# A change to a kernel

A Trainium2 kernel in raw Bass. Each change is traced through the code before it is run; then its result is given, and at the end why.

## The inputs

From the reference program:

~~~python
D_MODEL = 1024
BATCH = 1
SEQ = 512
DEPTH = 2
CHUNK = 64
HEAD_DIM = 64
CONV_WIDTH = 4
ROPE_THETA = 10000.0
EPS = 1e-6
N_BRANCH = 4
LRU_WIDTH = D_MODEL
LRU_BLOCKS = D_MODEL // HEAD_DIM
LRU_BLOCK = LRU_WIDTH // LRU_BLOCKS
LRU_C = 8.0
SSD_WIDTH = D_MODEL
SSD_HEAD_DIM = 64
SSD_HEADS = SSD_WIDTH // SSD_HEAD_DIM
SSD_GROUPS = 2
SSD_STATE = 128
SSD_CONV_CH = SSD_WIDTH + 2 * SSD_GROUPS * SSD_STATE
SWA_HEADS = D_MODEL // HEAD_DIM
SWA_KV_HEADS = 4
SWA_WIDTH = SWA_HEADS * HEAD_DIM
SWA_KV_WIDTH = SWA_KV_HEADS * HEAD_DIM
WINDOW = 128
WINDOW_CHUNKS = WINDOW // CHUNK
DIFF_HEADS = D_MODEL // (2 * HEAD_DIM)
DIFF_WIDTH = DIFF_HEADS * 2 * HEAD_DIM
Q_BLOCK = 128
IN_SIZES = (LRU_WIDTH, LRU_WIDTH,
            SSD_WIDTH, SSD_CONV_CH, SSD_HEADS,
            SWA_WIDTH, SWA_KV_WIDTH, SWA_KV_WIDTH, SWA_WIDTH,
            DIFF_WIDTH, DIFF_WIDTH, DIFF_WIDTH, DIFF_WIDTH,
            N_BRANCH * D_MODEL)
D_IN = sum(IN_SIZES)
~~~

The reference program's inputs, by name, type and shape:

~~~text
x: float32 [1, 512, 1024]
pre_norm_g: float32 [2, 1024]
w_in: float32 [2, 1024, 15376]
b_merge: float32 [2, 4096]
lru_conv_w: float32 [2, 4, 1024]
lru_conv_b: float32 [2, 1024]
lru_w_r: float32 [2, 16, 64, 64]
lru_b_r: float32 [2, 1024]
lru_w_i: float32 [2, 16, 64, 64]
lru_b_i: float32 [2, 1024]
lru_lambda: float32 [2, 1024]
ssd_conv_w: float32 [2, 4, 1536]
ssd_conv_b: float32 [2, 1536]
ssd_dt_bias: float32 [2, 16]
ssd_a_log: float32 [2, 16]
ssd_d: float32 [2, 16]
ssd_norm_g: float32 [2, 1024]
swa_sinks: float32 [2, 16]
diff_lq1: float32 [2, 64]
diff_lk1: float32 [2, 64]
diff_lq2: float32 [2, 64]
diff_lk2: float32 [2, 64]
diff_norm_g: float32 [2, 128]
w_branch: float32 [2, 4, 1024, 1024]
w_out: float32 [2, 1024, 1024]
post_norm_g: float32 [2, 1024]
~~~

## The kernel

This version passes the check below. Parts that the changes do not touch are left out, as marked.

~~~python
import math
from contextlib import ExitStack
import numpy as np
import concourse.bass as bass
from concourse import mybir
F32 = mybir.dt.float32
F16 = mybir.dt.float16
BF16 = mybir.dt.bfloat16
ACT = mybir.ActivationFunctionType
ALU = mybir.AluOpType
AX = mybir.AxisListType.X
P = 128
D = 1024
S = 512
L = 2
KT = D // P
ST = S // P
HD = 64
# ... lines 19 to 31 left out
PANELS = []
# ... lines 33 to 54 left out
SLOT = {(k, i): p for p, (k, i, _, _) in enumerate(PANELS)}
# ... lines 56 to 61 left out
ROTATED = ("kc", "qc", "qd", "kd")
# ... lines 63 to 65 left out
SWA0 = SLOT[("qc", 0)] + 3
# ... lines 67 to 72 left out
SCAN_SLOT = {(SLOT[("vc", 0)] if _j == 3 else SLOT[("ga", _j)] + 2): _j for _j in range(4)}
# ... lines 74 to 81 left out
PER_LAYER = {
# ... lines 83 to 85 left out
    "fin_ss": 4, "fin_sum": 4, "first_cols": 2, "first_hi": 2, "first_in": 16, "first_lo": 2, "first_par": 3,
    "first_turned": 1, "gate_ready": 32, "h_hi": 16, "h_lo": 16, "hi_done": 79, "lam_e": 2, "lo_done": 79,
    "load0": 624, "lru_a2": 8, "lru_beta": 4, "lru_bw": 8, "lru_gates": 8, "lru_par": 1, "lru_v": 8, "lru_vv": 8,
    "lru_w": 8, "lru_ww": 8, "lru_y": 8, "m_acc": 24, "m_hi": 8, "m_lo": 8, "out_sq": 8, "pool_chain": 8,
    "post_in": 16, "pre_ss": 4, "rope_dma": 832, "rope_done": 13, "rope_hi": 26, "rope_lo": 26, "rope_sin": 13,
# ... lines 91 to 97 stand in the diff
def at(name, n, layer):
    return (layer - (name in ENTERED_BY_PARTS)) * PER_LAYER[name] + n
def product_steps(p):
# ... lines 101 to 131 left out
A_G, A_BM, A_CW, A_CB, A_BR, A_BI, A_LAM, A_N = 0, 8, 40, 72, 80, 88, 96, 104
B_CW, B_CB, B_NG, B_DG, B_N = 0, 48, 60, 68, 69
R_DTB, R_AL, R_D, R_SINK, R_LQ, R_LI, R_N = 0, 16, 32, 48, 64, 320, 322
def program(nc, x, w_in, w_branch, w_out, w_r, w_i, cols_a, cols_b, rows, post_g, consts, out):
    ctx = ExitStack()
    with ctx:
# ... lines 138 to 141 left out
        M = sb("M", [P, 8, S])
        ys = sb("ys", [P, 2, 4096])
        X = sb("X", [P, 11264])
        Y = sb("Y", [P, 8416])
# ... lines 146 to 152 left out
        halfA = sb("halfA", [P, A_N])
# ... lines 154 to 158 left out
        PS = ctx.enter_context(nc.psum_tensor("PS", [P, 8, 512], F32))
# ... lines 160 to 164 left out
        Y_HI = [half(0, 0), half(1, 0)]
        Y_LO = [half(0, 1), half(1, 1)]
        cbuf, rbuf, wbuf, abuf = (M[:, 2 * i:2 * i + 2, :] for i in range(4))
        lru_mem = ys[:, 1, :].rearrange("p (t s) -> p t s", s=S)
        vbuf, gbuf, hbuf = (lru_mem[:, 2 * i:2 * i + 2, :] for i in range(3))
# ... lines 170 to 186 left out
        kloD = [stacked(Y[:, 6144 + 1024 * b:7168 + 1024 * b]) for b in range(2)]
        rhi, rlo = (T[:, a:a + 512].bitcast(F16).rearrange("p (u s) -> p u s", u=2) for a in (512, 0))
        vD = [X[:, 6144 + 1024 * b:7168 + 1024 * b].bitcast(F16).rearrange("p (h c n) -> p h c n", h=2, c=ST) for b in range(2)]
        rraw, rswap, rcos = (X[:, 8192 + 1024 * b:9216 + 1024 * b].rearrange("p (u s) -> p u s", u=2) for b in range(3))
        kC, kloC = stacked(Y[:, 0:1024]), stacked(Y[:, 1024:2048])
        vC, vE = (Y[:, a:a + 1024].bitcast(F16).rearrange("p (h c n) -> p h c n", h=2, c=ST) for a in (2048, 7168))
# ... lines 193 to 199 stand in the diff
        est = Y[:, 4096:5120].rearrange("p (j l) -> p j l", j=8)
        xdt, xw, state, yt = (Y[:, 5120 + 512 * i:5632 + 512 * i].rearrange("p (j n) -> p j n", j=8) for i in range(4))
        gm = Y[:, 7168:7296]
        dtv, dta, cs, ecs, dend, cdec = (Y[:, 7296 + 64 * i:7360 + 64 * i].rearrange("p (c j) -> p c j", c=ST) for i in range(6))
        spw = Y[:, 7680:8400].rearrange("p (i n) -> p i n", n=72)
        ea = Y[:, 8400:8416]
        inter = Y[:, 7680:8192].rearrange("p (j n) -> p j n", j=8)
        csT = Y[0:HD, 7680:7808]
# ... lines 208 to 232 left out
        nsink, nsp8 = small[:, 125:133], small[:, 133:141]
        tapsA, tapsB = taps[:, 0:32], taps[:, 32:80]
        gss, grin = small[:, 92:96], small[:, 96:100]
# ... lines 236 to 242 stand in the diff
                 "lru_vv", "lru_ww", "lru_beta", "lru_bw", "lru_y", "y_hi", "y_lo", "conv_tanh", "conv_silu",
                 "xt_done", "xt_read", "rope_dma", "rope_sin", "rope_done", "rope_hi", "rope_lo", "rope_stack",
                 "ssd_x", "ssd_g", "ssd_exp", "ssd_mt", "ssd_y", "ssd_read", "ssd_out", "ssd_st",
                 "ssd_ss", "ssd_norm", "norm_in", "yb_hi", "yb_lo", "yb_in", "sw_vE", "sw_s", "sw_m", "sw_e", "sw_n", "sw_hi",
                 "sw_lo", "sw_turned", "vc_hi", "sw_o", "sw_y", "lam_e", "df_s", "df_m", "df_e", "df_a", "df_hi", "df_lo", "df_turned0", "df_turned1", "vd_hi", "df_o", "df_or",
                 "df_sq", "df_n", "df_nT", "df_y", "m_acc", "m_hi", "m_lo", "out_sq", "fin_sum", "fin_ss", "x_new",
# ... lines 249 to 268 left out
        def load_columns(sp, of_layer):
            sp.dma_start(rowsA, cols_a[of_layer:of_layer + 1].rearrange("a r p -> (a r) p")).then_inc(s["cols_in"], 16)
# ... lines 271 to 296 left out
        def start_scalar(act, layer):
            act.wait_ge(s["first_in"], at("first_in", 16, layer))
            act.activation(wsp[:, 0, 0], stage[:, 0], ACT.Copy, scale=WS).then_inc(s["first_hi"], 1)
            act.wait_ge(s["step_in"], at("step_in", 16, layer))
            act.activation(dtws[:, 0], dtw, ACT.Copy, scale=WS).then_inc(s["first_hi"], 1)
        def second_scalar(act, layer):
            act.wait_ge(s["second_in"], at("second_in", 16, layer))
            act.activation(wsp[:, 1, 0], stage[:, 1], ACT.Copy, scale=WS).then_inc(s["hi_done"], 1)
# ... lines 305 to 308 left out
        def start_vector(dve, layer):
            dve.wait_ge(s["first_hi"], at("first_hi", 1, layer))
            low_half(dve, wsp[:, 0], stage[:, 0]).then_inc(s["first_lo"], 1)
            dve.wait_ge(s["first_hi"], at("first_hi", 2, layer))
            low_half(dve, dtws, dtw).then_inc(s["first_lo"], 1)
        def start_parameters(dve, layer):
            dve.wait_ge(s["first_cols"], at("first_cols", 2, layer))
            dve.tensor_scalar(halfA[:, :], colA[:, :], 0.5, None, ALU.mult).then_inc(s["first_par"], 1)
            dve.tensor_scalar(tapsA, colA[:, A_CW:A_CW + 32], IWS, None, ALU.mult).then_inc(s["first_par"], 1)
            dve.tensor_scalar(tapsB, colB[:, B_CW:B_CW + 48], IWS, None, ALU.mult).then_inc(s["first_par"], 1)
# ... lines 319 to 321 left out
        def turned_hi(act, layer, last):
            for k in range(KT):
                act.wait_ge(s["xn_T"], at("xn_T", KT * last + k + 1, layer))
# ... lines 325 to 335 left out
        def _(sp):
# ... lines 337 to 345 left out
            sp.dma_start(Y[:, 0:K_N - K_KEPT], consts[:, K_KEPT:K_N]).then_inc(s["masks_in"], 16)
            sp.dma_start(K[:, K_COS:K_KEPT], consts[:, K_COS:K_KEPT]).then_inc(s["tables_in"], 16)
            def one_layer(layer, nxt):
                def load_panel(n):
                    if n == NS:
                        sp.wait_ge(s["first_lo"], at("first_lo", 1, layer))
# ... lines 352 to 363 stand in the diff
                        sp.wait_ge(s["rows_out"], at("rows_out", 16, layer))
                        sp.wait_ge(s["lru_gates"], at("lru_gates", 8, layer))
                    if q == 1:
                        sp.wait_ge(s["lru_y"], at("lru_y", 8, layer))
# ... lines 368 to 394 left out
                def turn_normed(g):
# ... lines 396 to 398 left out
                    for h, y in enumerate((Y_HI[1], Y_LO[1])):
                        sp.dma_start_transpose(y[:, 4 * g:4 * g + 4, :].rearrange("p t (c n) -> p (t c) n", n=P), turned_z[g][h])\
                            .then_inc(s["yb_in"], 16)
                for p in range(2, NP):
                    load_panel(p)
                    if p == ROWS_OUT_AT:
                        sp.wait_ge(s["cs_rows"], at("cs_rows", 1, layer))
                        load_norm(0)
# ... lines 407 to 416 stand in the diff
                            sp.wait_ge(s["sw_s"], at("sw_s", 2 * (i - 1), layer))
                        for t, (own, other) in enumerate(((slice(0, HD), slice(HD, P)), (slice(HD, P), slice(0, HD)))):
                            if kind == "kc":
# ... lines 420 to 422 left out
                            elif kind == "qc":
# ... lines 424 to 436 left out
                    if PANELS[p - 2][0] in ROTATED:
                        sp.wait_ge(s["act_free"], at("act_free", act_frees(2 * (p - 2) + 1), layer))
                        if rope_index(p - 2) > 0:
                            sp.wait_ge(s["rope_done"], at("rope_done", rope_index(p - 2), layer))
# ... lines 441 to 443 left out
                sp.dma_start(pg, post_g[layer:layer + 1].rearrange("a b n -> (a b) n").to_broadcast([P, D]))\
                    .then_inc(s["post_in"], 16)
# ... lines 446 to 449 left out
                else:
                    for q in range(ST):
                        for u in range(2):
                            sp.wait_ge(s["x_new"], at("x_new", 2 * q + u + 1, layer))
                            sp.dma_start(out[0, q * P:q * P + P, S * u:S * u + S], xres[:, q, S * u:S * u + S]).then_inc(s["stored"], 16)
                    sp.wait_ge(s["stored"], 32 * ST)
# ... lines 456 to 458 left out
        def _(pe):
            pe.wait_ge(s["consts_in"], 16)
            start_tensor(pe, 0)
            def one_layer(layer, nxt):
                def mm(o, a, b, start, stop):
                    return pe.matmul(o, a, b, start=start, stop=stop, skip_group_check=True)
# ... lines 465 to 539 left out
                    last.then_inc(s["tile_done"], 1)
# ... lines 541 to 598 left out
                def between(p):
                    if p == 0:
                        pe.wait_ge(s["first_lo"], at("first_lo", 2, layer))
# ... lines 602 to 608 left out
                    if p == SUMS_IN:
# ... lines 610 to 615 left out
                        mm(PS[0:HD, 7, 0:P], d, tri, True, True).then_inc(s["cs_done"], 1)
# ... lines 617 to 629 left out
                def local_out(p):
                    if SWA0 + 2 <= p < SWA0 + 10:
                        for e in range(2):
                            n = 2 * (p - 2 - SWA0) + e
                            j, i = divmod(n, 4)
                            if n == 0:
                                pe.wait_ge(s["sw_vE"], at("sw_vE", 3, layer))
                            if e == 0:
                                pe.wait_ge(s["sw_turned"], at("sw_turned", 16 * (n // 2 + 1), layer))
                                if n >= 2:
                                    pe.wait_ge(s["sw_y"], at("sw_y", n // 2, layer))
                            for c in range(2):
                                for k, (h, hp) in enumerate(((0, 0), (1, 0), (0, 1))):
                                    keys = (vC if c else vE)[:, h, i, HD * j:HD * j + HD]
                                    for t in range(2):
                                        o = PS[HD * t:HD * t + HD, 6 + e, 0:PW].rearrange("p (u n) -> p u n", u=2)[:, :, HD * c:HD * c + HD]
                                        exps = sPT[(n // 2) % 2][:, hp, e].rearrange("p (g n) -> p g n", n=P)[:, 2 * c:2 * c + 2, HD * t:HD * t + HD]
                                        last = mm(o, keys, exps, k == 0, k == 2)
                        last.then_inc(s["sw_o"], 1)
                def gates(p):
                    if p > 0 and PANELS[p - 1][0] == "ga":
# ... lines 651 to 664 stand in the diff
                        for u in range(2):
                            n = [8, 0, 2, 4, 6].index(i) * 2 + u
                            pe.wait_ge(s["conv_silu"], at("conv_silu", conv_tiles(SLOT[("conv", i)]) - 8 + 1 + u, layer))
# ... lines 668 to 706 left out
                def turn(of, k):
                    if k == 0:
                        pe.wait_ge(s["xn_ready"], at("xn_ready", 3, of))
                        pe.wait_ge(s["first_cols"], at("first_cols", 2, of))
                    if k >= 4:
                        pe.wait_ge(s["h_lo"], at("h_lo", k - 3, of))
                    for q in range(3):
                        last = pe.transpose(turned_at(k, 0)[:, P * q:P * q + P], Mseq[:, q, k * P:k * P + P], ident)
                    last.then_inc(s["xn_T"], 1)
# ... lines 716 to 756 left out
                        last.then_inc(s["tile_done"], 1)
# ... lines 758 to 784 left out
                    part_product(0, 0, late).then_inc(s["tile_done"], 1)
                    part_product(0, 1, late).then_inc(s["tile_done"], 1)
                    between(0)
                    part_product(1, 0, late).then_inc(s["tile_done"], 1)
# ... lines 789 to 798 left out
        def _(act):
# ... lines 800 to 821 left out
            def one_layer(layer, nxt):
                def link(ins):
                    chain[0] += 1
                    ins.then_inc(s["act_chain"], 1)
                    act.wait_ge(s["act_chain"], chain[0])
# ... lines 827 to 831 left out
                        act.wait_ge(s["tile_done"], at("tile_done", 2 * (p - NB + 1), layer))
                    act.activation(split_part(p, 0), stage[:, n % NS], ACT.Copy, scale=WS).then_inc(s["hi_done"], 1)
                def copy(o, i, scale=1.0):
                    return act.activation(o, i, ACT.Copy, scale=scale)
                def evacuate(p, u):
# ... lines 837 to 839 left out
                    act.wait_ge(s["tile_done"], at("tile_done", tile + 1, layer))
# ... lines 841 to 849 left out
                    elif kind in ("xa", "conv"):
# ... lines 851 to 855 left out
                        if kind == "xa":
                            t = 2 * i + u
                            tap, bias = tapsA[:, 24 + t:25 + t], colA[:, A_CB + t:A_CB + t + 1]
                        else:
                            t = i + u
                            tap, bias = tapsB[:, 36 + t:37 + t], colB[:, B_CB + t:B_CB + t + 1]
                        if p == 0:
                            act.wait_ge(s["first_par"], at("first_par", 3, layer))
                        act.activation(cbuf[:, u, :], bank, ACT.Identity, scale=tap, bias=bias).then_inc(s["conv_first"], 1)
                    elif kind in ROTATED:
# ... lines 866 to 872 left out
                        copy(rraw[:, u, :], bank, IWS if kind in ("kc", "kd") else IWS / 8).then_inc(s["act_free"], 1)
                    elif kind == "vd":
                        if i >= 2:
                            act.wait_ge(s["df_o"], at("df_o", 8 * (i - 1), layer))
                        copy(vD[i % 2][:, 0, 2 * u:2 * u + 2, :].rearrange("p c n -> p (c n)"), bank, IWS).then_inc(s["vd_hi"], 1)
                    elif kind == "vc":
                        copy(vC[:, 0, 2 * u:2 * u + 2, :].rearrange("p c n -> p (c n)"), bank, IWS).then_inc(s["vc_hi"], 1)
                    elif kind == "out":
                        square = 3072 + S * (2 * i + u)
                        act.activation(Y[:, square:square + S], bank, ACT.Square, accum_out=part[:, i, u:u + 1]).then_inc(s["out_sq"], 1)
# ... lines 883 to 885 left out
                def decays(p):
                    if p in SSD_SLOT:
# ... lines 888 to 891 left out
                        act.activation(est, seg[q % 2], ACT.Exp, scale=-1.0).then_inc(s["ssd_exp"], 1)
                    if p in SSD_END:
                        square(SSD_END[p], ST - 1)
                        act.activation(gss, gss, ACT.Sqrt, scale=1.0 / (512 * P * P), bias=eps).then_inc(s["ssd_ss"], 1)
                def exponentials(p):
                    if DIFF0 <= p < DIFF0 + 16:
                        for e in range(2):
# ... lines 899 to 906 left out
                            act.activation(dsum[:, e], dsum[:, e], ACT.Copy, scale=1.0 / PV_SCALE).then_inc(s["df_e"], 1)
                def local_hi(p):
                    if SWA0 <= p < SWA0 + 8:
                        k = p - SWA0
                        act.wait_ge(s["sw_n"], at("sw_n", k + 1, layer))
                        if k >= 1:
# ... lines 913 to 937 stand in the diff
                            n = conv_tiles(p - 1) + u
                            act.wait_ge(s["dve_free"], at("dve_free", dve_frees(2 * (p - 1) + u), layer))
                            if n - 8 >= 2:
                                act.wait_ge(s["conv_silu"], at("conv_silu", n - 8 - 1, layer))
                            act.activation(rbuf[:, u, :], cbuf[:, u, :], ACT.Tanh, scale=0.5).then_inc(s["conv_tanh"], 1)
                    if SWA0 <= p < SWA0 + 8:
                        k = p - SWA0
# ... lines 945 to 974 left out
                def middle(p):
                    if p - 1 in DIFF_END:
                        h2 = DIFF_END[p - 1]
                        for u in range(2):
                            act.wait_ge(s["df_y"], at("df_y", 2 * h2 + u + 1, layer))
                            if h2 == 0 and u == 0:
                                act.wait_ge(s["tile_done"], at("tile_done", 2 * (SLOT[("br", 7)] + 1), layer))
                            copy(Y_HI[1][:, 2 * h2 + u, :], dy[:, u, :]).then_inc(s["y_hi"], 1)
                    if p in TURN_OF:
                        i = TURN_OF[p]
                        for u in range(2):
# ... lines 986 to 988 left out
                            if i == 8:
                                copy(Bseq[:, :, P * u:P * u + P], src).then_inc(s["xt_read"], 1)
                            else:
                                t = (i + u) % 4
                                copy(xs[i // 4][:, :, P * t:P * t + P], src, 0.5).then_inc(s["xt_read"], 1)
                    if p in SSD_END:
# ... lines 995 to 998 left out
                        copy(by_columns(turned_z[g][0]), z[g].rearrange("p c (t n) -> p t c n", n=P)).then_inc(s["yb_hi"], 1)
                def differences_hi(p):
                    if DIFF0 <= p < DIFF0 + 16:
                        for e in range(2):
# ... lines 1003 to 1007 left out
                            copy(dH[:, e, 0:nk], dE[:, e, 0, 0:nk]).then_inc(s["df_hi"], 1)
                def value_out(p):
                    if p in DIFF_END:
                        act.wait_ge(s["df_nT"], at("df_nT", 2 * DIFF_END[p] + 2, layer))
                    if DIFF0 < p <= DIFF0 + 16:
                        for e in range(2):
                            n = 2 * (p - 1 - DIFF0) + e
                            act.wait_ge(s["df_o"], at("df_o", n + 1, layer))
                            copy(dO[:, n % 8, :], PS[:, 5 + 2 * e, 0:P], 1.0 / PV_SCALE)
                            if n >= 2:
# ... lines 1018 to 1024 stand in the diff
                        h2 = DIFF_END[p + 1]
                        act.wait_ge(s["df_or"], at("df_or", 8 * h2 + 8, layer))
                        act.activation(dss[:, h2 % 2], dss[:, h2 % 2], ACT.Sqrt, scale=1.0 / P, bias=eps).then_inc(s["df_sq"], 1)
                        act.activation(small[:, 100:101], eps, ACT.Exp)
                def rotated_hi(p):
                    kind, i = PANELS[p - 1][0:2]
                    n = rope_index(p - 1)
                    act.wait_ge(s["rope_done"], at("rope_done", n + 1, layer))
                    if kind == "qc":
                        if i == 0:
                            act.wait_ge(s["ssd_norm"], at("ssd_norm", 2, layer))
                        act.wait_ge(s["rope_stack"], at("rope_stack", stacked_after(n - 1), layer))
                        copy(rhi, rcos).then_inc(s["rope_hi"], 2)
                        return
                    dst = {"kc": kC, "qd": qD[i % 2], "kd": kD[i % 2]}[kind]
                    if kind in ("qd", "kd") and i >= 2:
                        act.wait_ge(s["df_s"], at("df_s", 8 * (i - 1), layer))
                    for t in range(2):
                        copy(dst[HD * t:HD * t + HD, t], rcos[HD * t:HD * t + HD]).then_inc(s["rope_hi"], 1)
                def falls(q):
# ... lines 1045 to 1048 left out
                    for j in range(8):
                        last = act.activation(seg[q % 2][:, j, :], seg[q % 2][:, j, :], ACT.Relu, scale=-1.0,
                                              bias=cs[:, c, 8 * g + j:8 * g + j + 1])
                    last.then_inc(s["ssd_fall"], 1)
                def after(p):
# ... lines 1054 to 1057 left out
                    if SWA0 + 2 <= p < SWA0 + 10:
                        k = p - 2 - SWA0
                        j, i = divmod(2 * k, 4)
                        act.wait_ge(s["sw_y"], at("sw_y", k + 1, layer))
                        if k == 0:
                            act.wait_ge(s["tile_done"], at("tile_done", 2 * (SLOT[("br", 3)] + 1), layer))
                        copy(Y_HI[0][:, 2 * j:2 * j + 2, i * P:i * P + PW], sy).then_inc(s["y_hi"], 1)
                    if PANELS[p][0] == "br" and PANELS[p][1] >= 12:
                        i = PANELS[p][1] - 12
                        for u in range(2):
                            act.wait_ge(s["m_acc"], at("m_acc", 16 + 2 * i + u + 1, layer))
                            if i == 0 and u == 0:
                                act.wait_ge(s["tile_done"], at("tile_done", 2 * (SLOT[("br", 11)] + 1), layer))
                            copy(Y_HI[0][:, 2 * i + u, :], M[:, 2 * i + u, :], 1.0 / P).then_inc(s["m_hi"], 1)
                for p in range(NP):
                    decays(p)
                    exponentials(p)
                    if p > 0:
                        for n in splits_in(p):
# ... lines 1077 to 1082 stand in the diff
                        evacuate(p, 1)
                        for n in splits_in(p):
                            split_hi(n)
# ... lines 1086 to 1094 left out
                    if p >= OUT0:
                        q = p - OUT0
                        act.wait_ge(s["fin_sum"], at("fin_sum", q + 1, layer))
                        act.activation(ss[:, q:q + 1], ss[:, q:q + 1], ACT.Sqrt, scale=1.0 / D, bias=eps64).then_inc(s["fin_ss"], 1)
                        if nxt:
                            act.wait_ge(s["x_new"], at("x_new", q + 1, layer))
                            link(act.activation(ys[:, 1, D * q:D * q + D], xres[:, q, :], ACT.Square, accum_out=nss[:, q:q + 1]))
                            act.activation(nss[:, q:q + 1], nss[:, q:q + 1], ACT.Sqrt, scale=1.0 / D, bias=eps).then_inc(s["pre_ss"], 1)
# ... lines 1103 to 1112 left out
        def _(dve):
            def scale_x(q):
# ... lines 1115 to 1117 left out
                dve.tensor_scalar(Mseq[:, q, :], xres[:, q, :], nrin[:, q:q + 1], None, ALU.mult).then_inc(s["xn_ready"], 1)
# ... lines 1119 to 1124 left out
            low_half(dve, wsp[:, 0], stage[:, 0]).then_inc(s["first_lo"], 1)
# ... lines 1126 to 1130 left out
            low_half(dve, dtws, dtw).then_inc(s["first_lo"], 1)
# ... lines 1132 to 1134 left out
            dve.tensor_copy(masks[:, :], Y[:, 0:3 * P]).then_inc(s["tables_cast"], 1)
            chain = [0]
            def one_layer(layer, nxt):
                def link(ins):
                    chain[0] += 1
                    ins.then_inc(s["dve_chain"], 1)
                    dve.wait_ge(s["dve_chain"], chain[0])
# ... lines 1142 to 1149 left out
                def convolve(u, bank, taps, col, step):
                    for k in (2, 1):
                        link(stt(cbuf[:, u, 3 - k:S], bank[:, 0:S - 3 + k], taps[:, col + step * k:col + step * k + 1], cbuf[:, u, 3 - k:S],
                                 ALU.mult, ALU.add))
                    stt(cbuf[:, u, 3:S], bank[:, 0:S - 3], taps[:, col:col + 1], cbuf[:, u, 3:S], ALU.mult, ALU.add).then_inc(s["dve_free"], 1)
                def evacuate(p, u):
                    kind, i, _, _ = PANELS[p]
                    tile = 2 * p + u
                    bank = PS[:, tile % 4]
# ... lines 1159 to 1164 stand in the diff
                            g, b = G[:, u].rearrange("p (c n) -> p c n", c=2), bank.rearrange("p (c n) -> p c n", c=2)
                        else:
                            if kind == "gc" and i >= 3 and u == 0:
                                dve.wait_ge(s["sw_y"], at("sw_y", 2 * (i - 2), layer))
# ... lines 1169 to 1181 left out
                    elif kind == "br":
                        dve.wait_ge(s["act_free"], at("act_free", act_frees(tile - 2), layer))
                        dve.wait_ge(s["tile_done"], at("tile_done", tile + 1, layer))
# ... lines 1185 to 1192 left out
                    if u == 1 and kind in ROTATED:
# ... lines 1194 to 1197 left out
                        if n >= 1:
                            dve.wait_ge(s["rope_hi"], at("rope_hi", 2 * n, layer))
                            dve.wait_ge(s["rope_lo"], at("rope_lo", 2 * n, layer))
# ... lines 1201 to 1312 left out
                def between(p):
                    if p == 0:
                        dve.wait_ge(s["rows_in"], at("rows_in", 16, layer))
                        dve.wait_ge(s["dt_raw"], at("dt_raw", 1, layer))
                        bias = rowp[:, R_DTB:R_DTB + 16].unsqueeze(1).to_broadcast([P, ST, 16])
# ... lines 1318 to 1382 left out
                def rotated(p):
                    if p > 0 and PANELS[p - 1][0] in ROTATED:
                        n = rope_index(p - 1)
                        dve.wait_ge(s["rope_sin"], at("rope_sin", n + 1, layer))
                        tt(rcos, rcos, rswap, ALU.add).then_inc(s["rope_done"], 1)
                def rotated_lo(p):
                    if p > 0 and PANELS[p - 1][0] == "qc":
                        n = rope_index(p - 1)
                        dve.wait_ge(s["rope_hi"], at("rope_hi", 2 * n + 2, layer))
                        dve.wait_ge(s["rope_stack"], at("rope_stack", stacked_after(n - 1), layer))
                        tt(rlo, rcos, rhi, ALU.subtract).then_inc(s["rope_lo"], 2)
                def local_lo(p):
                    if SWA0 <= p < SWA0 + 8:
                        dve.wait_ge(s["sw_hi"], at("sw_hi", p - SWA0 + 1, layer))
# ... lines 1397 to 1417 left out
                for p in range(NP):
# ... lines 1419 to 1421 left out
                    attention = DIFF0 <= p < DIFF0 + 16 or SWA0 <= p < SWA0 + 8
                    if not attention and p > 0:
                        for n in splits_in(p):
# ... lines 1425 to 1434 stand in the diff
                            split_lo(n)
                    differences_lo(p)
# ... lines 1437 to 1439 left out
                    if p == 0:
                        evacuate(p, 1)
                        for n in splits_in(p):
# ... lines 1443 to 1449 stand in the diff
                    if p >= OUT0:
                        q = p - OUT0
                        if nxt and q == 3:
                            turned_lo(dve, nxt, 0)
                        if q == 0:
                            dve.wait_ge(s["post_in"], at("post_in", 16, layer))
# ... lines 1456 to 1458 left out
                        dve.wait_ge(s["out_sq"], at("out_sq", 2 * q + 1, layer))
                        gained(0)
                        dve.wait_ge(s["out_sq"], at("out_sq", 2 * q + 2, layer))
# ... lines 1462 to 1466 left out
                        if not nxt:
                            for u in range(2):
                                half_q = slice(S * u, S * u + S)
                                stt(xres[:, q, half_q], Mseq[:, q, half_q], rin[:, q:q + 1], xres[:, q, half_q], ALU.mult, ALU.add)\
                                    .then_inc(s["x_new"], 1)
                        if nxt:
                            stt(xres[:, q, :], Mseq[:, q, :], rin[:, q:q + 1], xres[:, q, :], ALU.mult, ALU.add).then_inc(s["x_new"], 1)
                            dve.wait_ge(s["pre_ss"], at("pre_ss", q + 1, layer))
                            link(dve.reciprocal(nrin[:, q:q + 1], nss[:, q:q + 1]))
                            dve.tensor_scalar(Mseq[:, q, :], xres[:, q, :], nrin[:, q:q + 1], None, ALU.mult).then_inc(s["xn_ready"], 1)
# ... lines 1477 to 1486 left out
        def _(pool):
            def one_layer(layer, nxt):
# ... lines 1489 to 1496 left out
                def rotated_lo(p):
                    kind, i = PANELS[p][0:2]
                    n = rope_index(p)
                    pool.wait_ge(s["rope_hi"], at("rope_hi", 2 * n + 2, layer))
                    if kind == "qd":
                        pool.wait_ge(s["rope_stack"], at("rope_stack", stacked_after(n - 1), layer))
                    hi = {"kc": kC, "qd": qD[i % 2], "kd": kD[i % 2]}[kind]
                    for t in range(2):
                        own = slice(HD * t, HD * t + HD)
# ... lines 1506 to 1514 stand in the diff
                        pool.wait_ge(s["lru_beta"], at("lru_beta", j + 1, layer))
                        for u in range(2):
                            t = 2 * j + u
                            pool.wait_ge(s["lru_ww"], at("lru_ww", t + 1, layer))
                            tt(wbuf[:, u, :], wbuf[:, u, :], vbuf[:, u, :], ALU.mult).then_inc(s["lru_bw"], 1)
# ... lines 1520 to 1537 left out
                    if p > 0 and PANELS[p - 1][0] in ROTATED:
                        rope(p - 1)
                        if PANELS[p - 1][0] != "qc":
                            rotated_lo(p - 1)
# ... lines 1542 to 1547 stand in the diff
                        pool.wait_ge(s["ssd_norm"], at("ssd_norm", 2, layer))
                        pool.wait_ge(s["dve_free"], at("dve_free", dve_frees(2 * SLOT[("vc", 0)] + 1), layer))
                        pool.tensor_copy(vE[0:HD], vC[0:HD]).then_inc(s["sw_vE"], 1)
                        pool.wait_ge(s["sw_vE"], at("sw_vE", 1, layer))
                        pool.tensor_copy(vE[HD:P, :, 1:ST], vC[HD:P, :, 0:ST - 1]).then_inc(s["sw_vE"], 1)
                        pool.wait_ge(s["sw_vE"], at("sw_vE", 2, layer))
                        pool.tensor_copy(vE[HD:P, :, 0], vC[HD:P, :, 0]).then_inc(s["sw_vE"], 1)
                        pool.wait_ge(s["sw_vE"], at("sw_vE", 3, layer))
                    if SWA0 + 2 <= p < SWA0 + 10:
                        k = p - 2 - SWA0
                        j, i = divmod(2 * k, 4)
                        pool.wait_ge(s["y_hi"], at("y_hi", 8 + k + 1, layer))
                        tt(Y_LO[0][:, 2 * j:2 * j + 2, i * P:i * P + PW], sy, Y_HI[0][:, 2 * j:2 * j + 2, i * P:i * P + PW],
                           ALU.subtract).then_inc(s["y_lo"], 1)
                    if p - 1 in DIFF_END:
                        h2 = DIFF_END[p - 1]
                        for u in range(2):
                            pool.wait_ge(s["y_hi"], at("y_hi", 16 + 2 * h2 + u + 1, layer))
                            tt(Y_LO[1][:, 2 * h2 + u, :], dy[:, u, :], Y_HI[1][:, 2 * h2 + u, :], ALU.subtract).then_inc(s["y_lo"], 1)
# ... lines 1567 to 1581 left out
def rope_index(p):
    return sum(PANELS[q][0] in ROTATED for q in range(p))
def shape_constants():
# ... lines 1585 to 1593 left out
    for b in (0, HD):
        k[b, K_ML:K_ML + HD] = 1
        k[b + 1, K_ML + HD:K_ML + P] = 1
        k[b, K_MR:K_MR + HD] = NEG
        k[b, K_MR + 192:K_MR + 256] = NEG
        k[b + 1, K_MR:K_MR + P] = NEG
    return k
def kernel(**inputs):
    import concourse.bacc as bacc
# ... lines 1603 to 1614 stand in the diff
                               + [li.astype(np.float32), (1 - li).astype(np.float32)], axis=1).reshape(L, 1, R_N),
        "post_g": a["post_norm_g"].reshape(L, 1, D),
        "consts": shape_constants(),
# ... lines 1618 to 1624 left out
~~~

## The check

Each version is built for the chip and then run in the instruction-level simulator with its race detector on. The run must end, and the outputs must be finite and agree with the reference within bounds. A version can fail by a data race, a semaphore race, a deadlock, NaN or inf, wrong values, a read of memory that it has not written, or a refusal by the build. The simulator fills memory that was never written with NaN and refuses most reads of bytes that still belong to an earlier tile.

## Change 1, to the kernel above

~~~diff
--- before.py
+++ after.py
@@ -91,7 +91,7 @@
     "rope_stack": 704, "rows_in": 16, "second_in": 16, "sp_exp": 1, "sp_in": 1, "norm_in": 32, "yb_in": 64, "ssd_exp": 8, "ssd_g": 8,
     "ssd_mt": 8, "ssd_norm": 2, "ssd_out": 8, "ssd_read": 8, "ssd_ss": 2, "ssd_st": 6, "ssd_fall": 8, "ssd_x": 8,
     "ssd_y": 8, "step_in": 16, "sw_hi": 8, "sw_lo": 8, "sw_turned": 128, "vc_hi": 2, "sw_e": 8, "sw_m": 8, "sw_n": 8, "sw_o": 8, "sw_s": 8,
-    "sw_vE": 3, "sw_y": 8, "tile_done": 160, "wbd_in": 64, "wbd_zero": 1, "x_new": 4, "xn_T": 16, "xn_ready": 4,
+    "sw_vE": 3, "sw_y": 8, "tile_done": 160, "wgate_in": 64, "x_new": 4, "xn_T": 16, "xn_ready": 4,
     "xt_done": 10, "xt_read": 10, "y_hi": 24, "y_lo": 24, "yb_hi": 2, "yb_lo": 2,
 }
 ENTERED_BY_PARTS = {"xn_T", "h_hi", "h_lo"}
@@ -193,7 +193,7 @@
         qC = [Y[:, 3072 + 1024 * b:4096 + 1024 * b].bitcast(F16).rearrange("p (u c t n) -> p t u c n", u=2, c=8, t=2) for b in range(2)]
         qC_chunks = [Y[:, 3072 + 1024 * b:4096 + 1024 * b].bitcast(F16).rearrange("p (u c n) -> p u c n", u=2, c=8) for b in range(2)]
         gC = [v.rearrange("p (u s) -> p u s", u=2) for v in (Y[:, 5120:6144], Y[:, 6144:7168], X[:, 6144:7168])]
-        wbd = Y[:, 3072:5120].rearrange("p (t r n) -> p t r n", t=8, r=2)
+        wgate = Y[:, 3072:4096].rearrange("p (t r n) -> p t r n", t=8, r=2)
         dtw = Y[:, 2048:2176].rearrange("p (k n) -> p k n", k=KT)
         dtws = Y[:, 2176:2304].bitcast(F16).rearrange("p (h k n) -> p h k n", h=2, k=KT)
         seg = [Y[:, 3072:4096].rearrange("p (j l) -> p j l", j=8), M[:, 6:8, :].rearrange("p u (j l) -> p (u j) l", j=4)]
@@ -236,7 +236,7 @@
         kept = ["consts_in", "masks_in", "x_in0", "x_in1", "x_in2", "x_in3", "first_ss", "first_rin", "eps_set", "tables_in", "tables_cast",
                 "whole_T", "whole_hi", "whole_lo"]
         names = ["cols_in", "first_in", "step_in", "second_in", "rows_in", "first_turned", "first_cols", "first_hi",
-                 "first_lo", "first_par", "xn_ready", "stored", "wbd_zero", "wbd_in", "post_in", "load0", "load1",
+                 "first_lo", "first_par", "xn_ready", "stored", "wgate_in", "post_in", "load0", "load1",
                  "hi_done", "lo_done", "tile_done", "act_free", "dve_free", "gate_ready", "act_chain", "dve_chain",
                  "pool_chain", "xn_T", "h_hi", "h_lo", "dt_raw", "dt_taken", "sp_in", "sp_exp", "dta_ready", "cs_done",
                  "cs_ready", "dec_ready", "lru_par", "conv_first", "lru_gates", "lru_a", "lru_v", "lru_w", "lru_a2",
@@ -352,12 +352,13 @@
                     if n > NS:
                         sp.wait_ge(s["lo_done"], at("lo_done", n - NS, layer))
                     sp.dma_start(stage[:, n % NS], panel_source(LOADS[n], layer)).then_inc(load[n % NS], 16)
-                sp.wait_ge(s["wbd_zero"], at("wbd_zero", 1, layer))
+                if layer > 0:
+                    sp.wait_ge(s["out_sq"], at("out_sq", 4, layer - 1))
                 for r, w in enumerate((w_r, w_i)):
                     for o in range(2):
-                        sp.dma_start(wbd[HD * o:HD * o + HD, :, r, HD * o:HD * o + HD],
+                        sp.dma_start(wgate[HD * o:HD * o + HD, :, (r + o) % 2, :],
                                      w[layer:layer + 1].rearrange("a (t o) i j -> o i (a t) j", o=2)[o])\
-                            .then_inc(s["wbd_in"], 16)
+                            .then_inc(s["wgate_in"], 16)
                 def load_rows_of_sums(q):
                     g, c = divmod(q, 4)
                     if q == 0:
@@ -407,10 +408,11 @@
                         sp.dma_start(sums[layer], csT).then_inc(s["rows_out"], 16)
                     if p in ROWS_IN_AT:
                         load_rows_of_sums(ROWS_IN_AT[p])
-                    if p >= 4 and PANELS[p - 4][0] in ROTATED:
-                        kind, i = PANELS[p - 4][0:2]
-                        sp.wait_ge(s["rope_hi"], at("rope_hi", 2 * rope_index(p - 4) + 2, layer))
-                        sp.wait_ge(s["rope_lo"], at("rope_lo", 2 * rope_index(p - 4) + 2, layer))
+                    of = p - 3 if PANELS[p - 3][0] == "qc" else p - 4
+                    if of >= 0 and PANELS[of][0] in ROTATED:
+                        kind, i = PANELS[of][0:2]
+                        sp.wait_ge(s["rope_hi"], at("rope_hi", 2 * rope_index(of) + 2, layer))
+                        sp.wait_ge(s["rope_lo"], at("rope_lo", 2 * rope_index(of) + 2, layer))
                         if kind == "qc" and i == 0:
                             sp.wait_ge(s["ssd_out"], at("ssd_out", 8, layer))
                         if kind == "qc" and i >= 2:
@@ -651,14 +653,16 @@
                         for u in range(2):
                             t = 2 * PANELS[p - 1][1] + u
                             if t == 0:
-                                pe.wait_ge(s["wbd_in"], at("wbd_in", 64, layer))
+                                pe.wait_ge(s["wgate_in"], at("wgate_in", 64, layer))
                                 pe.wait_ge(s["dt_taken"], at("dt_taken", 1, layer))
                             if t >= 2:
                                 pe.wait_ge(s["lru_w"], at("lru_w", t - 1, layer))
                                 pe.wait_ge(s["lru_v"], at("lru_v", t - 1, layer))
                             pe.wait_ge(s["dve_free"], at("dve_free", dve_frees(2 * SLOT[("xa", t // 2)] + u), layer))
-                            mm(PS[:, 4 + 2 * u, :], wbd[:, t, 0, :], cbuf[:, u, :], True, True)
-                            mm(PS[:, 5 + 2 * u, :], wbd[:, t, 1, :], cbuf[:, u, :], True, True).then_inc(s["lru_gates"], 1)
+                            for o in range(2):
+                                rows_of = slice(HD * o, HD * o + HD)
+                                last = mm(PS[:, 4 + 2 * u + o, :], wgate[rows_of, t].rearrange("p r n -> p (r n)"), cbuf[rows_of, u, :], True, True)
+                            last.then_inc(s["lru_gates"], 1)
                 def middle(p):
                     if p in TURN_OF:
                         i = TURN_OF[p]
@@ -913,25 +917,23 @@
                             act.wait_ge(s["sw_turned"], at("sw_turned", 16 * k, layer))
                         copy(sH[:, 0], sE.rearrange("p e g n -> p e (g n)")).then_inc(s["sw_hi"], 1)
                 def before(p):
-                    if p in SCAN_SLOT:
-                        for u in range(2):
-                            t = 2 * SCAN_SLOT[p] + u
-                            act.wait_ge(s["lru_y"], at("lru_y", t + 1, layer))
-                            copy(Y_HI[0][:, t, :], hbuf[:, u, :]).then_inc(s["y_hi"], 1)
                     if p > 0 and PANELS[p - 1][0] == "ga":
                         j = PANELS[p - 1][1]
                         act.wait_ge(s["lru_par"], at("lru_par", 1, layer))
                         for u in range(2):
                             t = 2 * j + u
                             act.wait_ge(s["lru_gates"], at("lru_gates", t + 1, layer))
-                            link(act.activation(rbuf[:, u, :], PS[:, 4 + 2 * u], ACT.Tanh, scale=0.5, bias=halfA[:, A_BR + t:A_BR + t + 1]))
+                            head0, head1 = slice(0, HD), slice(HD, P)
+                            act.activation(rbuf[head0, u, :], PS[head0, 4 + 2 * u], ACT.Tanh, scale=0.5, bias=halfA[head0, A_BR + t:A_BR + t + 1])
+                            link(act.activation(rbuf[head1, u, :], PS[head1, 5 + 2 * u], ACT.Tanh, scale=0.5, bias=halfA[head1, A_BR + t:A_BR + t + 1]))
                             act.activation(abuf[:, u, :], rbuf[:, u, :], ACT.Exp, scale=nsp4[:, t:t + 1], bias=nsp4[:, t:t + 1])\
                                 .then_inc(s["lru_a"], 1)
                             act.activation(vbuf[:, u, :], rbuf[:, u, :], ACT.Tanh, scale=sp4[:, t:t + 1], bias=sp4[:, t:t + 1])\
                                 .then_inc(s["lru_v"], 1)
                             act.activation(rbuf[:, u, :], rbuf[:, u, :], ACT.Exp, scale=nsp8[:, t:t + 1], bias=nsp8[:, t:t + 1])\
                                 .then_inc(s["lru_a2"], 1)
-                            act.activation(wbuf[:, u, :], PS[:, 5 + 2 * u], ACT.Tanh, scale=0.5, bias=halfA[:, A_BI + t:A_BI + t + 1])\
+                            act.activation(wbuf[head0, u, :], PS[head1, 4 + 2 * u], ACT.Tanh, scale=0.5, bias=halfA[head1, A_BI + t:A_BI + t + 1])
+                            act.activation(wbuf[head1, u, :], PS[head0, 5 + 2 * u], ACT.Tanh, scale=0.5, bias=halfA[head0, A_BI + t:A_BI + t + 1])\
                                 .then_inc(s["lru_w"], 1)
                     if p > 0 and PANELS[p - 1][0] == "conv":
                         for u in range(2):
@@ -1018,7 +1020,7 @@
                                 act.wait_ge(s["df_or"], at("df_or", n - 1, layer))
                             act.activation(dsq[:, e], PS[:, 5 + 2 * e, 0:P], ACT.Square, scale=1.0 / PV_SCALE, accum_out=dss[:, (n // 8) % 2, n % 8:n % 8 + 1])\
                                 .then_inc(s["df_or"], 1)
-                    if p > 0 and PANELS[p - 1][0] in ROTATED:
+                    if p > 0 and PANELS[p - 1][0] in ROTATED and not SWA0 <= p < SWA0 + 8:
                         rotated_hi(p)
                 def head_root(p):
                     if p + 1 in DIFF_END:
@@ -1077,6 +1079,8 @@
                             split_hi(n)
                     before(p)
                     differences_hi(p)
+                    if PANELS[p - 1][0] == "qc" and SWA0 <= p < SWA0 + 8:
+                        rotated_hi(p)
                     local_hi(p)
                     evacuate(p, 0)
                     if p == 0:
@@ -1159,6 +1163,8 @@
                     if kind in ("ga", "z", "gc", "gd"):
                         dve.wait_ge(s["gate_ready"], at("gate_ready", gate_uses(tile), layer))
                         if kind == "ga":
+                            if i > 0:
+                                dve.wait_ge(s["lru_y"], at("lru_y", 2 * i - 1 + u, layer))
                             dst, g, b = gbuf[:, u, :], G[:, u], bank
                         elif kind == "z":
                             dst = z[i // 2][:, 2 * u:2 * u + 2, PW * (i % 2):PW * (i % 2) + PW]
@@ -1425,10 +1431,12 @@
                             split_lo(n)
                     scans(p)
                     if SWA0 <= p < SWA0 + 8:
-                        rotated(p)
                         for n in splits_in(p):
                             split_lo(n)
+                        rotated(p)
                     before(p)
+                    if SWA0 <= p < SWA0 + 8:
+                        rotated_lo(p)
                     if DIFF0 <= p < DIFF0 + 16:
                         rotated(p)
                         for n in splits_in(p):
@@ -1443,7 +1451,8 @@
                             split_lo(n)
                     between(p)
                     middle(p)
-                    rotated_lo(p)
+                    if not SWA0 <= p < SWA0 + 8:
+                        rotated_lo(p)
                     if p > 0:
                         evacuate(p, 1)
                     after(p)
@@ -1506,9 +1515,6 @@
                         dst = {"kc": kloC[own, t], "qd": rlo[own], "kd": kloD[i % 2][own, t]}[kind]
                         tt(dst, rcos[own], hi[own, t], ALU.subtract).then_inc(s["rope_lo"], 1)
                         pool.wait_ge(s["rope_lo"], at("rope_lo", 2 * n + 1 + t, layer))
-                if layer > 0:
-                    pool.wait_ge(s["out_sq"], at("out_sq", 4, layer - 1))
-                pool.memset(wbd.rearrange("p t r n -> p (t r n)"), 0.0).then_inc(s["wbd_zero"], 1)
                 for p in range(NP):
                     if p > 0 and PANELS[p - 1][0] == "ga":
                         j = PANELS[p - 1][1]
@@ -1542,6 +1548,8 @@
                     if p in SCAN_SLOT:
                         for u in range(2):
                             t = 2 * SCAN_SLOT[p] + u
+                            pool.wait_ge(s["lru_y"], at("lru_y", t + 1, layer))
+                            pool.tensor_copy(Y_HI[0][:, t, :], hbuf[:, u, :]).then_inc(s["y_hi"], 1)
                             pool.wait_ge(s["y_hi"], at("y_hi", t + 1, layer))
                             tt(Y_LO[0][:, t, :], hbuf[:, u, :], Y_HI[0][:, t, :], ALU.subtract).then_inc(s["y_lo"], 1)
                     if p == SWA0 - 1:
@@ -1603,12 +1611,13 @@
     from concourse.bass_utils import run_bass_kernel_spmd
     a = {n: np.ascontiguousarray(v) for n, v in inputs.items()}
     tiles = lambda v: v.reshape(L, -1, P)
+    heads_swapped = lambda v: np.roll(tiles(v), HD, axis=2)
     li = np.array([[0.8 - 0.6 * math.exp(-0.3 * l)] for l in range(L)])
     arrays = {
         "x": a["x"], "w_in": a["w_in"], "w_branch": a["w_branch"].reshape(L * 4, D, D), "w_out": a["w_out"],
         "w_r": a["lru_w_r"], "w_i": a["lru_w_i"],
-        "cols_a": np.concatenate([tiles(a[n]) for n in ("pre_norm_g", "b_merge", "lru_conv_w", "lru_conv_b", "lru_b_r",
-                                                         "lru_b_i", "lru_lambda")], axis=1),
+        "cols_a": np.concatenate([tiles(a[n]) for n in ("pre_norm_g", "b_merge", "lru_conv_w", "lru_conv_b", "lru_b_r")]
+                                 + [heads_swapped(a["lru_b_i"]), tiles(a["lru_lambda"])], axis=1),
         "cols_b": np.concatenate([tiles(a[n]) for n in ("ssd_conv_w", "ssd_conv_b", "ssd_norm_g", "diff_norm_g")], axis=1),
         "rows": np.concatenate([a[n] for n in ("ssd_dt_bias", "ssd_a_log", "ssd_d", "swa_sinks", "diff_lq1", "diff_lk1",
                                                "diff_lq2", "diff_lk2")]
~~~

### Trace

1. Hunks in order.
   - PER_LAYER and `names`: `wbd_zero` and `wbd_in` go, `wgate_in: 64` comes.
   - `wgate` is Y[:, 3072:4096], viewed as [128, 8, 2, 64], replacing `wbd` at Y[:, 3072:5120].
   - SP weight loads: the wait is now `out_sq`, and the slot is `(r + o) % 2`.
   - SP stacking of rotated panels: `of` is p-3 for "qc", else p-4.
   - PE gates: two K=64 matmuls into banks 4+2u and 5+2u.
   - ACT gates: half-partition Tanhs; the copy of hbuf leaves ACT.
   - ACT `rotated_hi` and DVE `rotated`/`rotated_lo` move within local-attention trips.
   - DVE "ga": a new wait on `lru_y`.
   - Pool: the memset goes, the `Y_HI[0]` copy comes.
   - Host: `lru_b_i` is rolled by 64.

2. Are all bytes of wgate written before PE reads? The four DMAs are (r,o) = (0,0) to rows 0-63 slot 0, (0,1) to rows 64-127 slot 1, (1,0) to rows 0-63 slot 1, and (1,1) to rows 64-127 slot 0. All 128 rows and both slots are covered, giving 4*16 = 64 = `wgate_in`. PE waits for 64 at t == 0. Nothing unwritten remains, so the memset is not needed.

3. Is the layer-1 overwrite of Y[3072:4096] ordered? Squares lie at 3072+512*(2i+u), so those touching 3072:4096 are numbers 0 and 1. SP waits `at("out_sq", 4, layer - 1)`, which covers numbers 0 to 3. No printed line still names `wbd_zero` or `wbd_in`.

4. Does the gate algebra hold? For o=0 the stationary operand is [w_r | w_i], so bank 4+2u holds r of head 0 on partitions 0-63 and i of head 0 on 64-127. For o=1 it is [w_i | w_r], so bank 5+2u holds i of head 1 on 0-63 and r of head 1 on 64-127.
   ACT reads `PS[head0, 4+2u]` and `PS[head1, 5+2u]` for r, with unswapped bias. It reads `PS[head1, 4+2u]` into wbuf[head0] with bias on head1, where the roll by 64 put head 0's bias. The other half mirrors this, so the values agree.

5. Can the two matmuls collide? They use different row tiles (rows 0-63 and 64-127). The Trainium skill's PSUM page says different row tiles may not write one bank at once, but here the banks are 4+2u and 5+2u. The increment sits on the second matmul, and matmuls complete in program order. For t=2, PE waits `lru_w` 1 and `lru_v` 1; `lru_w` is on the last Tanh of tile 0, the last reader of that bank pair. Closed.

6. Does the Pool copy keep `y_hi` in order? Pool now supplies increments 1 to 8 and ACT supplies 9 onward. ACT's ninth waits `sw_y`, which follows `sw_o`, which follows `sw_vE` 3. Pool issues that at p == SWA0-1, after the last scan at SLOT vc if vc stands no later. Pool waits its own `y_hi` t+1 before the subtraction. The gbuf wait is 2i-1+u: i=1, u=0 gives 1, which is tile 0, the earlier user of gbuf[:, 0]. That is correct.

7. Does SP stack each rotated panel exactly once? The old condition tests panel p-4 only, so each slot z is treated once, at p = z+4. The new line is `of = p - 3 if PANELS[p - 3][0] == "qc" else p - 4`. Take a qc panel in slot z whose successor z+1 is not qc.
   - At p = z+3, PANELS[z] is "qc", so of = z and it is stacked.
   - At p = z+4, PANELS[z+1] is not "qc", so of = p-4 = z.
   - `PANELS[of][0] in ROTATED` is true, since ROTATED includes "qc", so the block runs on z a second time.

   The last qc always has such a successor, because br and out panels follow. If qc panels alternate with others, every one is repeated.

8. Does something in the block stop the repeat? `rope_hi` and `rope_lo` at 2*rope_index(of)+2 were already met at z+3. For i == 0 `ssd_out` 8 is met, and for i >= 2 `sw_s` 2*(i-1) is met. These waits pass straight through to `for t, (own, other) in ...` and `elif kind == "qc":`. The body at 424 to 436 is left out, but its test is on the kind alone, and the kind is the same both times.

9. What does the repeat touch? It reads rhi and rlo again, writes qC[i % 2] again and raises `rope_stack` again.
   PER_LAYER holds `rope_stack` at 704, unchanged, so counts run ahead from the first repeat. All later thresholds, including those of layer 1 based on 704, can be met before their own stacks have landed.

10. Who meets those bytes unordered? ACT's `copy(rhi, rcos)` for the next qc waits `stacked_after(n - 1)`, a count fixed for one stack per panel. The first set satisfies it, so ACT may overwrite rhi while the second set still reads it; DVE's `tt(rlo, ...)` has the same gap.
    For the last qc, the second set rewrites qC[1] while local-attention scores, released by the first set's count, read it. SP's repeat has no wait on `sw_s` covering those reads: for i=3 it waits only for 4.
    The repeat also writes the bytes that the first set's DMAs write. The Trainium skill's DMA page says two DMAs on one queue are not ordered without a completion wait, and none is printed here.

11. Is a panel also skipped? If a non-qc rotated panel stands just before a qc, then at its p = z+4 the slot p-3 is qc and it is passed over, with no later visit. Whether kc stands so is not printed, since PANELS lines 33 to 54 are left out. Such a skip would starve `rope_stack` or be hidden by surplus increments; nothing is claimed on it.

12. Moves of `rotated_hi`, `rotated` and `rotated_lo`: for each p in local attention, DVE issues `rotated`, then `before`, then `rotated_lo`, which waits `rope_hi` 2n+2. ACT issues `before`, then `rotated_hi`, which waits `rope_done` n+1. `rope_done` comes ahead of DVE's `before`, so no cycle is visible; parts of both `before` bodies are left out.

13. Weighing. The gate rework, the Y overlay and the Pool copy hold. The repeat stacking occurs on every schedule, at the latest for the last qc. Its first effect is accesses to rhi/rlo and qC that nothing orders. The mis-met `rope_stack` waits come along with it and could be reported as a semaphore race instead; a hang or wrong values are less likely to be met first. The forecast is a data race.

Verdict before the run: it fails with a data race (chance of passing: 12 in 100).

### Result

The version failed with a data race.

~~~text
RaceCondition: Single-core race (core 0)
WRITE(M) without proper synchronization with prior op READ(M) which is DVE instruction #69, but this WRITE is only synchronized with DVE instructions through #68.
Prior Instruction I-16656 : DVE TensorScalarPtr wait:S[lru_bw]>=1 out=[dt.float32@ys_set+6144:[[8192, 128], [1, 512]]] in=[dt.float32@M_set+3072:[[4096, 128], [1, 512]], 0, dt.float32@M_set+2048:[[4096, 128], [1, 512]]] op0=AluOpType.mult reverse0=False op1=AluOpType.add reverse1=False apply_transpose=False is_tensor_scalar_addr=False is_scalar_tensor_tensor=True is_tensor_tensor_scan=True negate_second_output=False  update:S[dve_chain]++1
Current Instruction I-13419 : ACT Activation wait:S[act_chain]>=4 out=[dt.float32@M_set+3072:[[4096, 128], [1, 512]]] in=[dt.float32@M_set+1024:[[4096, 128], [1, 512]], dt.float32@small_set+82:[[141, 128], [1, 1]], dt.float32@small_set+82:[[141, 128], [1, 1]], 0] func=ActivationFunctionType.Exp  update:S[lru_a]++1
~~~

## Trying a fix

The prior read is DVE #69, the scan behind `lru_bw` >= 1: M+3072 is `abuf[:, 0]`, M+2048 `wbuf[:, 0]`, ys+6144 `hbuf[:, 0]`. The later write, I-13419, is ACT's Exp into `abuf[:, 0]`, likely t = 2; ACT is ordered only through DVE #68. Removing ACT's `SCAN_SLOT` block took away the copy and also its `lru_y` wait, which held later gate trips behind the scan. The repair must supply that wait. Restored at `SCAN_SLOT`, without the copy, it also covers `wbuf` and ACT's later uses of M after the last scan; a wait in the gates alone would not. Steps 7 and 11 stand separately: `of` repeats the last qc and could skip a predecessor, so each rotated slot must be selected once.

~~~diff
--- before.py
+++ after.py
@@ -409,6 +409,5 @@
                     if p in ROWS_IN_AT:
                         load_rows_of_sums(ROWS_IN_AT[p])
-                    of = p - 3 if PANELS[p - 3][0] == "qc" else p - 4
-                    if of >= 0 and PANELS[of][0] in ROTATED:
+                    for of in [z for z in (p - 4, p - 3) if z >= 0 and PANELS[z][0] in ROTATED and (z == p - 3) == (PANELS[z][0] == "qc")]:
                         kind, i = PANELS[of][0:2]
                         sp.wait_ge(s["rope_hi"], at("rope_hi", 2 * rope_index(of) + 2, layer))
@@ -918,4 +917,6 @@
                         copy(sH[:, 0], sE.rearrange("p e g n -> p e (g n)")).then_inc(s["sw_hi"], 1)
                 def before(p):
+                    if p in SCAN_SLOT:
+                        act.wait_ge(s["lru_y"], at("lru_y", 2 * SCAN_SLOT[p] + 2, layer))
                     if p > 0 and PANELS[p - 1][0] == "ga":
                         j = PANELS[p - 1][1]
~~~

ACT again waits for both `lru_y` counts of each scan where the passing version did, while the copy stays on Pool, so the Exp follows the scan. The wait adds no count and stands in a place that did not deadlock. The selection visits each qc at p = z + 3 and every other rotated slot at p = z + 4, matching `rope_stack` 704. Remaining risk lies in the moved rotations, the half-partition gates and left-out waits that relied on ACT's copy. Chance of passing: 66 in 100.

The patched version passed the check.

The run confirms that both edits together pass the check, not on a chip; neither was tested alone. The `lru_y` wait cures the race but orders more than the reported race needs: ACT again stops at every `SCAN_SLOT` for both tiles, giving up part of its release. In "a wait in the gates alone would not", `wbuf` is wrongly included: a wait before the Exp into `abuf` also holds the Tanh into `wbuf` that follows it in ACT's queue. Whether ACT's later uses of M need the wait, and whether the stacks add up to 704, rests on left-out lines.

## Why change 1 failed

The rule is from the Trainium skill's overview: engines run independently unless a semaphore orders them. Before the change, ACT's in-order queue let one wait, placed for a copy, hold the next gates too. What PE waits on before those gates, `lru_w` 1, `lru_v` 1 and a `dve_free` count, does not say that the scan has read its inputs. A chip could overwrite abuf before or during the scan, giving wrong values; not run there.

The trace in hindsight. The outcome was forecast rightly but from a cause other than the one reported: step 13 rests on the repeated stacking of steps 7 to 10.

Step 13 is false in "the Pool copy hold". Step 6 checked `y_hi`, the subtraction and gbuf but not what else ACT's wait had held back; step 5 followed the PSUM banks, so abuf was never traced.

The repeat follows from the printed `of` line for the last qc. The patched version selects each rotated slot once, which also rules out the skip doubted in step 11. Neither was seen to fail in a run, and whether a panel was skipped depends on the left-out part of PANELS. Steps 8 and 12 also leaned on left-out lines.

To carry over. When a change takes a semaphore wait off an engine, list every later access and increment on that engine that the wait also held back, and find for each reused buffer (here abuf at tile t + 2) which remaining wait covers the earlier access that it conflicts with.
